# A change to a kernel

A Trainium2 kernel in Tile. Each change is traced through the code before it is run; then its result is given, and at the end why.

## The inputs

From the reference program:

~~~python
D_MODEL = 1024
BATCH = 1
SEQ = 256
DEPTH = 2
GRID_W = 64
CTX_LEN = 256
EPS = 1e-6
CONV_WIDTH = 512
CONV_K = 3
DA_HEADS = 4
DA_HEAD_DIM = 64
DA_V_DIM = 2 * DA_HEAD_DIM
DA_WIDTH = DA_HEADS * DA_V_DIM
EVEN_IN = 3 * CONV_WIDTH + 3 * DA_WIDTH
EVEN_MIX = CONV_WIDTH + DA_WIDTH
Q_BLOCK = 128
ROPE_BASE = 10000.0
LRU_WIDTH = 1024
LRU_BLOCKS = 8
LRU_BLOCK = LRU_WIDTH // LRU_BLOCKS
LRU_CONV_K = 4
LRU_C = 8.0
N_GROUPS = 4
EXPERTS_PER_GROUP = 4
N_EXPERTS = N_GROUPS * EXPERTS_PER_GROUP
D_EXPERT = 512
TOP_K = 2
N_EVEN = (DEPTH + 1) // 2
N_ODD = DEPTH // 2
kernel_name = "hybrid_conv_diffattn_rglru_hmoe_dit"
~~~

The reference program's inputs, by name, type and shape:

~~~text
x: float32 [1, 256, 1024]
c: float32 [1, 1024]
ctx: float32 [1, 256, 1024]
c_ctx: float32 [1024]
ada_w: float32 [2, 1024, 6144]
ada_b: float32 [2, 6144]
norm_mix: float32 [2, 1024]
norm_ffn: float32 [2, 1024]
ev_w_in: float32 [1, 1024, 3072]
ev_conv_w: float32 [1, 3, 512]
ev_conv_b: float32 [1, 512]
ev_q_norm: float32 [1, 64]
ev_k_norm: float32 [1, 64]
ev_lam_q1: float32 [1, 64]
ev_lam_k1: float32 [1, 64]
ev_lam_q2: float32 [1, 64]
ev_lam_k2: float32 [1, 64]
ev_sub_norm: float32 [1, 128]
ev_w_out: float32 [1, 1024, 1024]
od_w_in: float32 [1, 1024, 2048]
od_conv_w: float32 [1, 2, 4, 1024]
od_conv_b: float32 [1, 2, 1024]
od_w_a: float32 [1, 2, 8, 128, 128]
od_b_a: float32 [1, 2, 1024]
od_w_x: float32 [1, 2, 8, 128, 128]
od_b_x: float32 [1, 2, 1024]
od_lam: float32 [1, 2, 1024]
od_w_out: float32 [1, 1024, 1024]
moe_w_grp: float32 [2, 1024, 4]
moe_b_grp: float32 [2, 4]
moe_w_rt: float32 [2, 1024, 4, 4]
moe_b_rt: float32 [2, 4, 4]
moe_w_gate: float32 [2, 16, 1024, 512]
moe_w_up: float32 [2, 16, 1024, 512]
moe_w_down: float32 [2, 16, 512, 1024]
~~~

## The kernel

This version passes the check below. Parts that the changes do not touch are left out, as marked.

~~~python
import math
from collections import deque
from contextlib import ExitStack, nullcontext
import concourse.bass as bass
import concourse.tile as tile
from concourse import mybir
from concourse._compat import with_exitstack
F = mybir.dt.float32
R = mybir.dt.float32r
BF = mybir.dt.bfloat16
I32 = mybir.dt.int32
AF = mybir.ActivationFunctionType
ALU = mybir.AluOpType
AX = mybir.AxisListType.X
D = 1024
KD = 8
NT = 4
NU = 21
NP = 11
EPS = 1e-6
NE = 16
NL = 2
CAP0 = 128
CAP1 = 64
BIG = 4096
HEADS = 4
HD = 64
LAM0 = 0.8 - 0.6 * math.exp(-0.3 * 0)
@with_exitstack
def backbone(ctx: ExitStack, tc: tile.TileContext, a: dict, out: bass.AP):
    nc = tc.nc
    V, S, G, T = nc.vector, nc.scalar, nc.gpsimd, nc.tensor
    cst = ctx.enter_context(tc.tile_pool(name="cst", bufs=1))
    ps = ctx.enter_context(tc.tile_pool(name="ps", bufs=1, space=bass.MemoryType.PSUM))
    dr = ctx.enter_context(tc.tile_pool(name="dr", bufs=1, space=bass.MemoryType.DRAM))
    def view(t, shape, dt=F):
        n = math.prod(shape[1:])
        if dt != F:
            t = t.bitcast(dt)
        t = t[0:shape[0], 0:n]
        if len(shape) > 2:
            names = "abcd"[:len(shape) - 1]
            t = t.rearrange(f"p ({' '.join(names)}) -> p {' '.join(names)}", **dict(zip(names[1:], shape[2:])))
        return t
    class Ring:
        def __init__(self, pool, name, n, m):
            self.tiles = [pool.tile([128, m], F, name=f"{name}{i}") for i in range(n)]
            self.i = -1
        def next(self, shape, dt=F):
            self.i = (self.i + 1) % len(self.tiles)
            return view(self.tiles[self.i], shape, dt)
# ... lines 52 to 55 left out
    piece_turn = [0]
    def bank(shape, tag="a"):
        return (zs_ring if tag == "z" else as_ring).next(shape)
    def place(tag, n, shape, name, dt):
        m = n * 4 // mybir.dt.size(dt)
        return view(cst.tile([128, m], dt, name=name, tag=tag, bufs=1), shape)
    def piece(shape, name, dt=F):
        piece_turn[0] = (piece_turn[0] + 1) % NP
        return place(f"piece{piece_turn[0]}", 512, shape, name, dt)
    def unit(shape, name, dt=F):
        i = units.popleft()
        t = place(f"unit{i}", 2048, shape, name, dt)
        held[id(t)] = (t, i)
        return t
    def give(*vs):
        for v in vs:
            units.append(held.pop(id(v))[1])
    smalls = {}
    def small(shape, name, dt=F):
        key = (name, tuple(shape))
        if key not in smalls:
            smalls[key] = cst.tile(shape, dt, name=f"{name}_{len(smalls)}")
        return smalls[key]
# ... lines 79 to 81 left out
    def load_ahead(n=None):
        if n is not None:
            ahead[0] = n
        while todo and todo[0] and len(loaded) < ahead[0] and units:
            key, shape, src = todo.popleft()
            w = unit(shape, "w")
            nc.sync.dma_start(w, src)
            loaded.append((key, w))
    def resume(n):
        assert todo.popleft() is None
        load_ahead(n)
    def wtile(key):
        if not loaded:
            load_ahead(1)
        k, w = loaded.popleft()
        assert k == key, (k, key)
        load_ahead()
        return w
    def used(*ws):
        give(*ws)
        load_ahead()
    turn = [0]
    def lo_engine():
        turn[0] += 1
        return G if turn[0] % 6 == 0 else V
    def split(hi, lo, src, eng=None):
        S.activation(hi, src, AF.Copy)
        (eng or lo_engine()).tensor_sub(lo, src, hi.bitcast(F))
    def split_w(w):
        p = [unit(list(w.shape), "wsp", R) for _ in range(2)]
        c = w.shape[1] // 2
        for i in range(2):
            split(*[t[:, i * c:(i + 1) * c] for t in p], w[:, i * c:(i + 1) * c])
        used(w)
        return p
    final = [None]
    def mm3(o, l, r, start, stop):
        T.matmul(o, l[0], r[0], start=start, stop=False)
        T.matmul(o, l[0], r[1], start=False, stop=False)
        final[0] = T.matmul(o, l[1], r[0], start=False, stop=stop)
    def part(t, k):
        return [h[k // 4][:, k % 4] for h in t]
    def tokens_by(actT, key, nb):
        o = [bank([128, 512], "z") for _ in range(nb)]
        for k0 in range(0, KD, 4):
            p = split_w(wtile((*key, k0)))
            for kk in range(4):
                k = k0 + kk
                at = part(actT, k)
                for b in range(nb):
                    mm3(o[b], [t[:, b * 128:(b + 1) * 128] for t in at], [t[:, kk] for t in p], k == 0, k == KD - 1)
            give(*p)
        return o
    def split_cols(w, m, eng=None):
        p = unit([128, 2, KD, 128], "wsp", R)
        for k0 in (0, 4):
            split(p[:, 0, k0:k0 + 4], p[:, 1, k0:k0 + 4], w[:, k0:k0 + 4, m * 128:(m + 1) * 128], eng)
        return p
    def rows_by(actT, key, cols, between=lambda: None):
        w = wtile(key)
        o = None
        for m in range(2):
# ... lines 144 to 146 left out
            if m * cols % 512 == 0:
                o = bank([128, 512], "z")
            r = o[:, m * cols % 512:m * cols % 512 + cols]
            for k in range(KD):
                mm3(r, [p[:, i, k] for i in range(2)], [t[:, 0:cols] for t in part(actT, k)], k == 0, k == KD - 1)
                if k == 3:
                    between()
# ... lines 154 to 157 left out
    def evict(dst, src):
        evict_turn[0] += 1
        if evict_turn[0] % 2:
            S.activation(dst, src, AF.Copy)
        else:
            V.tensor_copy(dst, src)
    pi = piece([128, 128], "pi", I32)
    G.iota(pi, pattern=[[1, 128]], base=0, channel_multiplier=-1)
    ident = cst.tile([128, 128], F, name="ident")
    V.tensor_scalar(ident, pi, 0.0, None, op0=ALU.is_equal)
    before = cst.tile([128, 128], BF, name="before")
    V.tensor_scalar(before, pi, 0.0, None, op0=ALU.is_gt)
    ones_bf = cst.tile([128, 128], BF, name="ones_bf")
    V.memset(ones_bf, 1.0)
    io16 = cst.tile([128, 16], F, name="io16")
    G.iota(io16, pattern=[[1, 16]], base=0, channel_multiplier=0, allow_small_or_imprecise_dtypes=True)
    slot0 = cst.tile([128, 128], F, name="slot0")
    G.iota(slot0, pattern=[[1, 128]], base=0, channel_multiplier=0, allow_small_or_imprecise_dtypes=True)
    slot1 = cst.tile([128, 2, 64], F, name="slot1")
    G.iota(slot1, pattern=[[BIG, 2], [1, 64]], base=0, channel_multiplier=0, allow_small_or_imprecise_dtypes=True)
    fld = cst.tile([128, 2, NT, 3], F, name="fld")
    tok = cst.tile([128, NT], F, name="tok")
# ... lines 180 to 184 left out
    def load_x(s):
        n = ("x", "ctx")[s]
        xt[s] = unit([128, 2, D], "x" + n)
        nc.sync.dma_start(xt[s], a[n].rearrange("o (b p) d -> p (o b) d", p=128))
    def xb(b):
        return xt[b // 2][:, b % 2]
    cT = cst.tile([128, KD, 2], F, name="cT")
    nc.sync.dma_start(cT, a["cT"])
    normT = cst.tile([128, 2, KD], F, name="normT")
    nc.sync.dma_start(normT, a["normT"])
    def w_ada(l, g):
        todo.extend((("ada", l, g, k), [128, 2048], a["ada_w"][l, k * 128:(k + 1) * 128, g * 2048:(g + 1) * 2048])
                    for k in range(KD))
    def w_half(key, src):
        todo.extend(((*key, k0), [128, 4, 512], src[:, k0:k0 + 4]) for k0 in (0, 4))
    def w_rows(key, src):
        todo.append((key, [128, KD, 256], src))
    def w_first(l, es):
        for n in ("wg", "wu"):
            for k0 in (0, 4):
                todo.extend(((n, l, e, k0), [128, 4, 512], a[n][l, e][:, k0:k0 + 4]) for e in es)
    def w_second(l, es):
        for h in range(2):
            todo.extend((("wd", l, e, h), [128, 4, 512], a["wd"][l, e, h]) for e in es)
# ... lines 209 to 220 left out
    for e in range(NE):
        if e < NE - 1:
            w_first(0, [e + 1])
        w_second(0, [e])
    todo.append(None)
    for i in range(4):
        w_rows(("u", i), a["od_w_in"][4 + i])
        if i == 0:
            todo.extend((("wax", i), [128, 2, KD, 128], a["wax"][i]) for i in range(2))
    for i in range(4):
        w_rows(("y", i), a["od_w_in"][i])
    for k0 in (0, 4):
        todo.extend((("od_out", h, k0), [128, 4, 512], a["od_w_out"][h][:, k0:k0 + 4]) for h in range(2))
        if k0 == 0:
            w_ada(1, 2)
    w_first(1, [0, 1])
# ... lines 237 to 245 left out
    def constants():
        r = {}
        def load(n, shape, src, t=None):
            r[n] = cst.tile(shape, F, name=n) if t is None else view(t, shape)
            G.dma_start(r[n], src)
        def rows(n, m):
            return bass.AP(tensor=a[n].tensor, offset=a[n].offset, ap=[[0, 128], [1, m]])
# ... lines 253 to 263 left out
    sT = cst.tile([128, KD, 32], F, name="sT")
    V.memset(sT, 0.0)
    S.activation(sT[:, :, 0:2], cT, AF.Silu)
    mod, rows = {}, {}
    mods = deque(cst.tile([128, 512], F, name=f"mod{i}") for i in range(2))
    for t in mods:
        V.memset(t, 0.0)
    def ada(l, g, tag="z"):
        m = bank([128, 512], tag)
        r = mods[0]
        mods.rotate(-1)
        for s in range(2):
            G.dma_start(r[s::32], a["ada_b"][l, g * 2048:(g + 1) * 2048].rearrange("(j c) -> j c", j=4))
        if g == 2:
            gains = piece([64, 512], "gains")
            V.memset(gains, 0.0)
            for s in range(2):
                G.dma_start(gains[s::32], a["norm_ffn"][l].rearrange("(j c) -> j c", j=2))
        for k in range(KD):
            w = wtile(("ada", l, g, k))
            for j in range(4):
                T.matmul(m[32 * j:32 * j + 32], sT[:, k], w[:, j * 512:(j + 1) * 512],
                         start=(k == 0), stop=(k == KD - 1), tile_position=(0, 32 * j))
            used(w)
            if k < KD - 1:
                yield
        V.tensor_add(r, m, r)
        if g == 2:
            V.scalar_tensor_tensor(r[0:64], r[0:64], 1.0, gains, op0=ALU.add, op1=ALU.mult)
        mod[l, g] = r
        if g:
            rows[l, g] = dr.tile([2, 4, 512], F, name=f"rows{l}{g}")
            for s in range(2):
                nc.sync.dma_start(rows[l, g][s], r[s::32])
        yield
    def run(steps):
        for _ in steps:
            pass
    def mixer_scales(l):
        p = bank([128, 4, 128])
        for c in range(4):
            T.transpose(p[:, c], mod[l, 0][:, c * 128:(c + 1) * 128], ident)
        A = cst.tile([128, 2, KD], F, name=f"A{l}")
        B = cst.tile([128, 2, KD], F, name=f"B{l}")
        for s in range(2):
            for h in range(2):
                V.tensor_copy(B[:, s, 4 * h:4 * h + 4], p[:, :, 32 * h + s])
                V.scalar_tensor_tensor(A[:, s, 4 * h:4 * h + 4], p[:, :, 64 + 32 * h + s], 1.0,
                                       normT[:, l, 4 * h:4 * h + 4], op0=ALU.add, op1=ALU.mult)
        return A, B
    def row_tile(t, l, v, s):
        src = rows[l, v // 2][s, 2 * (v % 2):2 * (v % 2) + 2]
        nc.sync.dma_start(t, bass.AP(tensor=src.tensor, offset=src.offset, ap=[[0, 128], [1, D]]))
    def gate_rows(l, v, ns):
        t = unit([128, 2, D], "gates")
        for s in range(ns):
            row_tile(t[:, s], l, v, s)
        return t
    warmed = small([128, 1], "warmed")
    def warm(f, after=None):
        with tc.issue_after(after.ins) if after is not None else nullcontext():
            S.activation(warmed, ident[:, 0:1], f)
    def rsqrt(dst, ss, n, shape, tag=""):
        v = small(shape, "rs_v" + tag)
        V.tensor_scalar(v, ss, 1.0 / n, EPS, op0=ALU.mult, op1=ALU.add)
        y = small(shape, "rs_y" + tag)
        S.activation(y, v, AF.Sqrt)
        V.reciprocal(y, y)
        t = small(shape, "rs_t" + tag)
        V.tensor_mul(t, y, y)
        V.tensor_mul(t, t, v)
        V.tensor_scalar(t, t, -0.5, 1.5, op0=ALU.mult, op1=ALU.add)
        V.tensor_mul(dst, y, t)
    def normed_T(l, ready=lambda s: None):
        if l == 0:
            tiles = [[unit([128, 4, 512], "hT", R) for _ in range(2)] for _ in range(2)]
            hT = [[[t[:, :, s * 256:(s + 1) * 256] for t in h] for h in tiles] for s in range(2)]
        else:
            tiles = [[unit([128, KD, 256], "hT", R) for _ in range(2)] for _ in range(2)]
            hT = [[[t[:, 0:4], t[:, 4:8]] for t in pair] for pair in tiles]
        ss = small([128, NT], "ss")
        AB = None
        for s in range(2):
            ready(s)
            for b in (2 * s, 2 * s + 1):
                S.activation(piece([128, D], "sq", BF), xb(b), AF.Square, accum_out=ss[:, b:b + 1])
            r = small([128, 2], f"rstd{s}")
            rsqrt(r, ss[:, 2 * s:2 * s + 2], float(D), [128, 2], f"x{s}")
            xn = unit([128, 2, D], "xn")
            for b in range(2):
                V.tensor_scalar(xn[:, b], xb(2 * s + b), r[:, b:b + 1], None, op0=ALU.mult)
            if l == 0 or s == 1:
                give(xt[s])
            if AB is None:
                AB = mixer_scales(l)
            for k in range(0, KD, 2):
                p = bank([128, 2, 256])
                for i in range(2):
                    for b in range(2):
                        T.transpose(p[:, i, b * 128:(b + 1) * 128], xn[:, b, (k + i) * 128:(k + i + 1) * 128], ident)
                h = piece([128, 2, 256], "hk")
                A, B = [[t[:, s, k + i:k + i + 1] for i in range(2)] for t in AB]
                V.tensor_scalar(h[:, 0], p[:, 0], A[0], B[0], op0=ALU.mult, op1=ALU.add)
                S.activation(h[:, 1], p[:, 1], AF.Identity, scale=A[1], bias=B[1])
                split(*[t[k // 4][:, k % 4:k % 4 + 2] for t in hT[s]], h)
            give(xn)
        return tiles if l == 0 else (tiles, hT)
    def add_gated(b, h, y, g):
        hs = slice(h * 512, (h + 1) * 512)
        t = piece([128, 512], "gy")
        V.tensor_mul(t, y, g[:, hs])
        V.tensor_add(xb(b)[:, hs], xb(b)[:, hs], t)
    def out_proj(mixT, key, nb, gates):
        for h in range(2):
            ws = [split_w(wtile((key, h, k0))) for k0 in (0, 4)]
            for b in range(nb):
                y = bank([128, 512], "z")
                for k in range(KD):
                    mm3(y, [t[:, b * 128:(b + 1) * 128] for t in part(mixT, k)],
                        [t[:, k % 4] for t in ws[k // 4]], k == 0, k == KD - 1)
                add_gated(b, h, y, gates[:, b // 2])
            give(*ws[0], *ws[1])
    def even_mixer():
        lam = small([128, 4], "lam")
        pr = small([128, HD], "lpr")
        for i in range(2):
            V.scalar_tensor_tensor(pr, lamv[:, 2 * i], 1.0, lamv[:, 2 * i + 1], op0=ALU.mult, op1=ALU.mult,
                                   accum_out=lam[:, i:i + 1])
        S.activation(lam[:, 0:2], lam[:, 0:2], AF.Exp)
        V.tensor_sub(lam[:, 2:3], lam[:, 0:1], lam[:, 1:2])
        V.tensor_scalar(lam[:, 3:4], lam[:, 2:3], LAM0, -1.0, op0=ALU.add, op1=ALU.mult)
# ... lines 395 to 404 left out
        def heads(t, banks):
# ... lines 406 to 414 left out
            for b in range(NT):
# ... lines 416 to 418 left out
                if b < 2:
# ... lines 420 to 424 left out
                    V.tensor_add(t1, t1, t2.rearrange("p g i d -> p g (i d)"))
                else:
                    G.tensor_mul(t1, rw, qkg[:, t:t + 1].to_broadcast([128, 8, HD]))
                V.tensor_mul(rw, t1, rb)
            return raw
        def headsT(raw):
            tT = unit([128, HEADS, 512], "qT")
            for h in range(HEADS):
                p = bank([128, 512])
                for b in range(NT):
                    T.transpose(p[:, b * 128:(b + 1) * 128], raw[:, b, h * 128:(h + 1) * 128], ident)
                evict(tT[:, h], p)
            give(raw)
            return tT
# ... lines 439 to 448 left out
        def scores(h, b):
            nk = 512 if b < 2 else 256
            k0 = 512 - nk
            e = [piece([128, 512], "e") for _ in range(2)]
            mx = small([128, 8], f"mx{(h * NT + b) % 4}")
            sp = [bank([128, 512]) for _ in range(2)]
            for m in range(2):
                T.matmul(sp[m][:, 0:nk], qT[64 * m:64 * m + 64, h, b * 128:(b + 1) * 128],
                         kT[64 * m:64 * m + 64, h, k0:512], start=True, stop=True)
            for m in range(2):
                V.tensor_reduce(mx[:, m:m + 1], sp[m][:, 0:nk], axis=AX, op=ALU.max)
            V.tensor_scalar(mx[:, 2:4], mx[:, 0:2], -1.0 / 8.0, None, op0=ALU.mult)
            for m in range(2):
                S.activation(e[m][:, 0:nk], sp[m][:, 0:nk], AF.Exp, bias=mx[:, 2 + m:3 + m], scale=1.0 / 8.0,
                             accum_out=mx[:, 4 + m:5 + m])
            V.reciprocal(mx[:, 6:8], mx[:, 4:6])
            V.scalar_tensor_tensor(mx[:, 7:8], mx[:, 7:8], lam[:, 3:4], mx[:, 4:5], op0=ALU.mult, op1=ALU.mult)
            V.scalar_tensor_tensor(e[0][:, 0:nk], e[1][:, 0:nk], mx[:, 7:8], e[0][:, 0:nk], op0=ALU.mult, op1=ALU.add)
            return h, b, nk, e[0], mx, sp
        def values(st):
            h, b, nk, e, mx, (p, o) = st
            k0 = 512 - nk
            for c in range(nk // 128):
                T.transpose(p[:, c * 128:(c + 1) * 128], e[:, c * 128:(c + 1) * 128], ident)
            wT = piece([128, 512], "wT")
            S.activation(wT[:, 0:nk], p[:, 0:nk], AF.Copy)
            for c in range(nk // 128):
                T.matmul(o[:, 0:128], wT[:, c * 128:(c + 1) * 128], v[:, k0 // 128 + c, h * 128:(h + 1) * 128],
                         start=(c == 0), stop=(c == nk // 128 - 1))
            V.tensor_scalar(ob[:, b, h * 128:(h + 1) * 128], o[:, 0:128], mx[:, 6:7], None, op0=ALU.mult)
        def attention():
            st = None
            for h in range(HEADS):
                for b in range(NT):
                    nx = scores(h, b)
                    if st is not None:
                        values(st)
                    st = nx
                    yield
            values(st)
            yield
        att = attention()
        it = (o for i in range(6) for o in rows_by(hT, ("conv", i), 512, lambda: next(att, None)))
        for m in range(4):
            o = next(it)
# ... lines 494 to 505 left out
            if m in (1, 2):
                run(ada(0, m))
        next(it, None)
        run(ada(1, 0))
        run(att)
        give(*hT[0], *hT[1], qT, kT, v)
        mixT = [[unit([128, 4, 512], "mixT", R) for _ in range(2)] for _ in range(2)]
        for m in range(4):
            split(*part(mixT, m), outa[:, m])
        ss = small([128, NT, 4], "oss")
        for b in range(NT):
# ... lines 517 to 524 left out
        for h in range(HEADS):
            p = bank([128, 512])
            for b in range(NT):
                T.transpose(p[:, b * 128:(b + 1) * 128], ob[:, b, h * 128:(h + 1) * 128], ident)
            hi, lo = part(mixT, 4 + h)
            S.activation(hi, p, AF.Copy, scale=gs)
            V.scalar_tensor_tensor(lo, p, gs, hi.bitcast(F), op0=ALU.mult, op1=ALU.subtract)
        give(outa, ob)
        return mixT
    def moe_rows(l, ns):
        AB = []
        for s in range(ns):
            t = unit([128, 2, D], "AB")
            row_tile(t[:, 0], l, 4, s)
            row_tile(t[:, 1], l, 3, s)
            AB.append(t)
        return AB
    def moe_norm(l, nb, AB, fill=lambda: None):
        h2, ts = [], []
        lg = small([128, nb, 20], "lg")
        ss = small([128, NT], "ss2")
        def norm(b):
            if b % 2 == 0:
                ts.append(unit([128, 2, D], "h2"))
            j = piece([128, D], "sq", BF)
            S.activation(j, xb(b), AF.Square, accum_out=ss[:, b:b + 1])
            r = small([128, 1], f"rstd{b}")
            rsqrt(r, ss[:, b:b + 1], float(D), [128, 1], f"m{b}")
            h = ts[b // 2][:, b % 2]
            V.scalar_tensor_tensor(h, xb(b), r, AB[b // 2][:, 0], op0=ALU.mult, op1=ALU.mult)
            V.tensor_add(h, h, AB[b // 2][:, 1])
            h2.append(h)
        def logits(b):
            lp = bank([128, 20])
            for c0 in (0, 4):
                p = bank([128, 4, 128])
                for c in range(4):
                    T.transpose(p[:, c], h2[b][:, (c0 + c) * 128:(c0 + c + 1) * 128], ident)
                hT = piece([128, 4, 128], "h2T")
                evict(hT, p)
                for c in range(4):
                    T.matmul(lp, hT[:, c], wr[:, l, c0 + c], start=(c0 + c == 0), stop=(c0 + c == KD - 1))
            V.tensor_add(lg[:, b], lp, br[:, l])
# ... lines 568 to 575 left out
    def first_max(e, nb, oh, f, tag):
        m = small([128, nb], "fm_m" + tag)
        V.tensor_reduce(m, e, axis=AX, op=ALU.max)
        V.tensor_tensor(oh, e, m[:, :, None].to_broadcast([128, nb, 4]), op=ALU.is_lt)
        io4 = io16[:, None, 0:4].to_broadcast([128, nb, 4])
        V.scalar_tensor_tensor(oh, oh, 64.0, io4, op0=ALU.mult, op1=ALU.add)
        V.tensor_reduce(f, oh, axis=AX, op=ALU.min)
        V.tensor_tensor(oh, io4, f[:, :, None].to_broadcast([128, nb, 4]), op=ALU.is_equal)
        return m
    def route(nb, lg, cap):
        goh = small([128, nb, 4], "goh")
        gf = small([128, nb], "gf")
        gm = first_max(lg[:, :, 0:4], nb, goh, gf, "g")
        gx = small([128, nb, 4], "gx")
        V.tensor_tensor(gx, lg[:, :, 0:4], gm[:, :, None].to_broadcast([128, nb, 4]), op=ALU.subtract)
        S.activation(gx, gx, AF.Exp)
        psel = small([128, nb], "psel")
        V.tensor_reduce(psel, gx, axis=AX, op=ALU.add)
        V.reciprocal(psel, psel)
        es = small([128, nb, 4], "es")
        et = small([128, nb, 4, 4], "et")
        V.tensor_mul(et, lg[:, :, 4:20].rearrange("p b (g e) -> p b e g", g=4),
                     goh[:, :, None, :].to_broadcast([128, nb, 4, 4]))
        V.tensor_reduce(es, et, axis=AX, op=ALU.add)
        eoh = small([128, 2, nb, 4], "eoh")
        ef = small([128, 2, nb], "ef")
        m1 = first_max(es, nb, eoh[:, 0], ef[:, 0], "a")
        e2 = small([128, nb, 4], "e2")
        V.scalar_tensor_tensor(e2, eoh[:, 0], -1e30, es, op0=ALU.mult, op1=ALU.add)
        m2 = first_max(e2, nb, eoh[:, 1], ef[:, 1], "b")
        oh = small([128, 2, nb, 16], "oh")
        for i in range(2):
            V.tensor_mul(oh[:, i].rearrange("p b (g e) -> p b g e", g=4),
                         goh[:, :, :, None].to_broadcast([128, nb, 4, 4]),
                         eoh[:, i, :, None, :].to_broadcast([128, nb, 4, 4]))
        Mb = small([128, nb, 16], "Mb", BF)
        V.tensor_add(Mb, oh[:, 0], oh[:, 1])
        pp = bank([128, nb + 1, 16])
        for b in range(nb + 1):
            for c in range(min(b + 1, nb)):
                T.matmul(pp[:, b], before if c == b else ones_bf, Mb[:, c], start=(c == 0), stop=(c == min(b, nb - 1)))
        pos = small([128, 2, nb], "pos")
        tmp = small([128, 2, nb, 16], "rtmp")
        V.tensor_mul(tmp, oh, pp[:, None, 0:nb].to_broadcast([128, 2, nb, 16]))
        V.tensor_reduce(pos, tmp, axis=AX, op=ALU.add)
        w = small([128, 2, nb], "wsel")
        d = small([128, nb], "wd")
        V.tensor_sub(d, m2, m1)
        S.activation(d, d, AF.Exp)
        dn = small([128, nb], "wdn")
        V.tensor_scalar(dn, d, 1.0, None, op0=ALU.add)
        V.reciprocal(dn, dn)
        V.tensor_mul(w[:, 0], dn, psel)
        V.tensor_mul(w[:, 1], w[:, 0], d)
        key = small([128, 2, nb], "key")
        V.scalar_tensor_tensor(key, gf[:, None].to_broadcast([128, 2, nb]), 4.0, ef, op0=ALU.mult, op1=ALU.add)
        V.scalar_tensor_tensor(key, key, float(BIG), pos, op0=ALU.mult, op1=ALU.add)
        mc = small([128, 1], "mc")
        V.tensor_reduce(mc, pp[:, nb], axis=AX, op=ALU.max)
        over = small([128, 4], "over")
        V.tensor_scalar(over, slot0[:, 0:4], 128.0, float(cap), op0=ALU.mult, op1=ALU.add)
        V.tensor_scalar(over, over, mc, None, op0=ALU.is_lt)
        nr = small([128, 1], "nr")
        V.tensor_reduce(nr, over, axis=AX, op=ALU.add)
        nri = small([128, 1], "nri", I32)
        V.tensor_copy(nri, nr)
        return oh, pos, key, w, nri
    def put_parts(dst, p):
        if isinstance(dst, tuple):
            S.activation(dst[0], p, AF.Copy)
            V.tensor_sub(dst[1], p, dst[0].bitcast(F))
        else:
            evict(dst, p)
    def sliced(dst, c):
        return tuple(d[:, c] for d in dst) if isinstance(dst, tuple) else dst[:, c]
    def transposed(dst, src, nk):
        n = min(nk, 4)
        for c0 in range(0, nk, n):
            p = bank([128, n, 128])
            for c in range(n):
                T.transpose(p[:, c], src[:, (c0 + c) * 128:(c0 + c + 1) * 128], ident)
            put_parts(sliced(dst, slice(c0, c0 + n)), p)
        return dst
    def slots_by(actT, srcs, nk, done=used):
        o = bank([128, 512])
        n = 128 // len(srcs)
        for k0 in range(0, nk, 4):
            ws = [get(k0) for get in srcs]
            for k in range(4):
                for i, w in enumerate(ws):
                    T.matmul(o[i * n:(i + 1) * n], actT[:, k0 + k, i * n:(i + 1) * n], w[:, k],
                             start=(k0 + k == 0), stop=(k0 + k == nk - 1))
            done(*ws)
        return o
    silu = [None]
    def act_of(gp, up, gate=None):
        s = piece([128, 512], "silu")
        silu[0] = S.activation(s, gp, AF.Silu)
        t = piece([128, 512], "act")
        if gate is None:
            V.tensor_mul(t, up, s)
        else:
            V.scalar_tensor_tensor(t, up, gate, s, op0=ALU.mult, op1=ALU.mult)
        return t
    def down(t, y, srcs, done=used):
        actT = transposed(piece([128, 4, 128], "actT"), t, 4)
        for h in range(2):
            evict(y[:, h * 512:(h + 1) * 512], slots_by(actT, [s[h] for s in srcs], 4, done))
    def wget(n, l, e):
        return lambda k0: wtile((n, l, e, k0))
    def dget(l, e):
        return [lambda k0, h=h: wtile(("wd", l, e, h)) for h in range(2)]
    def slots_of(key, w, nb, target, off):
        Sl = piece([128, nb, 128], "Sl")
        Sw = piece([128, nb, 128], "Sw")
        ts = piece([128, 4, 128], "St")
        for b in range(nb):
            t = ts[:, b]
            V.tensor_scalar(Sl[:, b], target, key[:, 0, b:b + 1], off, op0=ALU.subtract, op1=ALU.is_equal)
            V.tensor_scalar(t, target, key[:, 1, b:b + 1], off, op0=ALU.subtract, op1=ALU.is_equal)
            V.tensor_scalar(Sw[:, b], Sl[:, b], w[:, 0, b:b + 1], None, op0=ALU.mult)
            V.scalar_tensor_tensor(Sw[:, b], t, w[:, 1, b:b + 1], Sw[:, b], op0=ALU.mult, op1=ALU.add)
            V.tensor_add(Sl[:, b], Sl[:, b], t)
        return Sl, Sw
    def gather_slots(hgT, h2, Sl):
        for c0 in range(0, KD, 4):
            p = bank([128, 4, 128])
            for c in range(4):
                k = c0 + c
                for b, h in enumerate(h2):
                    T.matmul(p[:, c], h[:, k * 128:(k + 1) * 128], Sl[:, b], start=(b == 0), stop=(b == len(h2) - 1))
            put_parts(sliced(hgT, slice(c0, c0 + 4)), p)
    def spill_rounds(l, cap, h2, key, w, nri, hy, buf, z=None):
        n = nc.values_load(nri[0:1, 0:1], min_val=0, max_val=4, skip_runtime_bounds_check_because="a sum of four compares")
        nb = len(h2)
        def keep(*ws):
            pass
        with tc.If(n > 0):
            more = unit([128, 2, D], "buf")
            buf = [view(t.rearrange("p a b -> p (a b)"), [128, 4, 512]) for t in (buf, more)]
            gates = gate_rows(l, 5, nb // 2)
            hgT, y = hy[:, 0].rearrange("p (k n) -> p k n", k=KD), hy[:, 1]
            turn = [0]
            if z is not None:
                V.memset(y, 0.0)
                for b in range(2 * NT):
                    G.dma_start(z[b * 128:(b + 1) * 128], y)
            cur = small([128, 128], "cur")
            V.tensor_scalar(cur, slot0, float(cap), None, op0=ALU.add)
            with tc.For_i(0, n, 1):
                with tc.For_i(0, NE, 1) as e:
                    def dyn(src):
                        def get(k0):
                            turn[0] += 1
                            t = buf[turn[0] % 2]
                            nc.sync.dma_start(t, src.rearrange("o p k f -> (o p) k f")[:, k0:k0 + 4])
                            return t
                        return get
                    Sl, Sw = slots_of(key, w, nb, cur, 0.0)
                    SwT = transposed(piece([128, nb, 128], "SwT"), Sw.rearrange("p b n -> p (b n)"), nb)
                    gather_slots(hgT, h2, Sl)
                    t = act_of(*[slots_by(hgT, [dyn(a[m][l, bass.ds(e, 1)])], KD, keep) for m in ("wg", "wu")])
                    down(t, y, [[dyn(a["wd"][l, bass.ds(e, 1), h]) for h in range(2)]], keep)
                    for b in range(nb):
                        for h in range(2):
                            o = bank([128, 512])
                            T.matmul(o, SwT[:, b], y[:, h * 512:(h + 1) * 512], start=True, stop=True)
                            add_gated(b, h, o, gates[:, b // 2])
                    V.tensor_scalar(cur, cur, float(BIG), None, op0=ALU.add)
                V.tensor_scalar(cur, cur, 128.0 - NE * BIG, None, op0=ALU.add)
            give(more, gates)
    def moe0(AB):
        steps = ada(1, 1)
        h2, ts, lg = moe_norm(0, NT, AB, lambda: [next(steps, None) for _ in range(2)])
        load_ahead(12)
        h2d = dr.tile([NT * 128, D], F, name="h2d")
# ... lines 752 to 758 left out
        V.tensor_mul(of, oh.rearrange("p i b e -> p (i b) e")[:, :, :, None].to_broadcast([128, 2 * NT, NE, 3]),
                     fld.rearrange("p i b f -> p (i b) f")[:, :, None, :].to_broadcast([128, 2 * NT, NE, 3]))
        tp = bank([128, NE, 3])
        for i in range(2):
            at = piece([128, NT, 128], "at")
# ... lines 764 to 775 left out
        z = dr.tile([2 * NT * 128, D], F, name="z")
# ... lines 777 to 779 left out
        def put(e, i):
            st = G.indirect_dma_start(
                out=z, out_offset=bass.IndirectOffsetOnAxis(ap=tid[:, e, 1:2], axis=0),
                in_=ys[:, i], in_offset=None, bounds_check=2 * NT * 128 - 1, oob_is_err=False)
            for q in puts:
                tc.declare_no_dep(st.ins, q.ins, reason="rows of other tokens")
            puts.append(st)
        def fetch(e):
            G.indirect_dma_start(out=hg[:, e % 2], out_offset=None, in_=h2d,
                                 in_offset=bass.IndirectOffsetOnAxis(ap=tid[:, e, 0:1], axis=0),
                                 bounds_check=NT * 128 - 1, oob_is_err=False)
# ... lines 791 to 796 left out
        def first(e):
            hgT = unit([128, 2, KD, 128], "hgT", R)
            parts = (hgT[:, 0], hgT[:, 1])
            if e == 0:
                gather_slots(parts, h2, own)
                give(*ts)
            else:
                transposed(parts, hg[:, e % 2], KD)
            hT = [[hgT[:, i, 0:4], hgT[:, i, 4:8]] for i in range(2)]
            o = [tokens_by(hT, (n, 0, e), 1)[0] for n in ("wg", "wu")]
            give(hgT)
            return act_of(*o, tg[:, e:e + 1])
        def second(e, t):
            at = (piece([128, 4, 128], "actT", R), piece([128, 4, 128], "actT", R))
            transposed(at, t, 4)
            for h in range(2):
                p = split_w(wtile(("wd", 0, e, h)))
                o = bank([128, 512])
                for k in range(4):
                    mm3(o, [a[:, k] for a in at], [a[:, k] for a in p], k == 0, k == 3)
                give(*p)
                hs = slice(h * 512, (h + 1) * 512)
                if e < NE - NL:
                    evict(ys[:, e % 2, hs], o)
                else:
                    y = yl[e - NE + NL]
                    put_parts((y[:, 0, hs], y[:, 1, hs]), o)
# ... lines 824 to 831 left out
        for e in range(NE):
            t2 = first(e + 1) if e + 1 < NE else None
            if e < NE - 3:
                fetch(e + 3)
# ... lines 836 to 839 left out
            if e == NE - NL - 1:
                yl = [unit([128, 2, D], "yl", R) for _ in range(NL)]
        warm(AF.Sqrt, silu[0])
        give(hg, ys)
        gates = gate_rows(0, 5, 2)
        own = unit([128, NL, NT, 128], "own", R)
        for j in range(NL):
            for b in range(NT):
                V.tensor_scalar(own[:, j, b], slot0, last[:, j, b:b + 1], None, op0=ALU.is_equal)
        zt = z.rearrange("(i b p) d -> i b p d", i=2, p=128)
        for b in range(NT):
            zb = unit([128, 2, D], "zb")
            for i in range(2):
                nc.sync.dma_start(zb[:, i], zt[i, b])
            G.tensor_add(zb[:, 0], zb[:, 0], zb[:, 1])
            V.tensor_mul(zb[:, 0], zb[:, 0], gates[:, b // 2])
            V.tensor_add(xb(b), xb(b), zb[:, 0])
            give(zb)
        resume(1)
        def ready(s):
            for b in (2 * s, 2 * s + 1):
                for h in range(2):
                    p = bank([128, 512], "az"[s])
                    for n in range(2 * NL):
                        T.matmul(p, own[:, n // 2, b], yl[n // 2][:, n % 2, h * 512:(h + 1) * 512],
                                 start=(n == 0), stop=(n == 2 * NL - 1))
                    add_gated(b, h, p, gates[:, s])
            if s == 1:
                give(gates, own, *yl)
        return ready
    def moe1(AB):
        nb = 2
        load_ahead(13)
        h2, ts, lg = moe_norm(1, nb, AB)
        oh, pos, key, w, nri = route(nb, lg, CAP1)
        ys = unit([128, 2, D], "ys")
        hgTs = unit([128, 2, D], "hgT")
        spill_rounds(1, CAP1, h2, key, w, nri, ys, hgTs)
        warm(AF.Silu)
        hgTs = hgTs.rearrange("p i (k n) -> p i k n", k=KD)
        acc = [[bank([128, 512], "z") for _ in range(2)] for _ in range(nb)]
        def first(pr):
            e = 2 * pr
            Sl, Sw = slots_of(key, w, nb, slot1.rearrange("p a b -> p (a b)"), -float(e * BIG))
            hgT = hgTs[:, pr % 2]
            gather_slots(hgT, h2, Sl)
            SwT = transposed(piece([128, nb, 128], "SwT"), Sw.rearrange("p b n -> p (b n)"), nb)
            return SwT, act_of(*[slots_by(hgT, [wget(n, 1, e + i) for i in range(2)], KD) for n in ("wg", "wu")])
        def second(pr, st):
            e = 2 * pr
            SwT, t = st
            y = ys[:, pr % 2]
            down(t, y, [dget(1, e + i) for i in range(2)])
            for b in range(nb):
                for h in range(2):
                    T.matmul(acc[b][h], SwT[:, b], y[:, h * 512:(h + 1) * 512], start=(pr == 0), stop=(pr == 7))
        st = first(0)
        for pr in range(NE // 2):
            st2 = first(pr + 1) if pr < 7 else None
            second(pr, st)
            st = st2
        gates = gate_rows(1, 5, 1)
        for b in range(nb):
            for h in range(2):
                add_gated(b, h, acc[b][h], gates[:, 0])
    def decay_rates():
        cl = cst.tile([128, 2, KD, 4], F, name="cl")
        lam = ocw[:, :, :, 7]
        t0, t1, t2, t3 = (cl[:, :, :, i] for i in range(4))
        V.tensor_scalar(t0, lam, -1.0, 0.0, op0=ALU.mult, op1=ALU.max)
        V.tensor_scalar(t1, lam, 0.0, 2.0, op0=ALU.min, op1=ALU.mult)
        V.tensor_sub(t1, t1, lam)
        S.activation(t1, t1, AF.Exp)
        V.tensor_scalar(t2, t1, 2.0, None, op0=ALU.add)
        t4 = small([128, 2, KD], "sp4")
# ... lines 915 to 923 left out
        V.scalar_tensor_tensor(t0, t3, 2.0, t0, op0=ALU.mult, op1=ALU.add)
        V.tensor_scalar(t1, t0, -8.0, None, op0=ALU.mult)
        V.tensor_scalar(t2, t0, 8.0, None, op0=ALU.mult)
        return cl
    def odd_mixer(ready):
        cl = decay_rates()
        w = wtile(("u", 0))
        wz = [split_cols(w, m, G) for m in range(2)]
        give(w)
# ... lines 933 to 936 left out
        items = [(way, d) for way in range(2) for d in range(2)]
        us, st, H = {}, {}, {}
        last = []
        def table(*args, **kw):
            with tc.issue_after(last.pop().ins) if last else nullcontext():
                last.append(S.activation(*args, **kw))
        def z(i):
            if i % 2 == 0:
                us[i // 2] = unit([128, 2, 2, 2, 256], "u")
            u = us[i // 2][:, i % 2]
            if i == 0:
                ps = wz
            else:
                w = wtile(("u", i))
                ps = [split_cols(w, m) for m in range(2)]
                used(w)
            o = [bank([128, 2, 256], "z") for _ in range(2)]
            for m, s in ((0, 0), (1, 0), (0, 1), (1, 1)) if i == 0 else ((0, 0), (0, 1), (1, 0), (1, 1)):
                for k in range(KD):
                    mm3(o[m][:, s], [ps[m][:, n, k] for n in range(2)], part(hT[s], k), k == 0, k == KD - 1)
                if s == 1:
                    give(ps[m])
                    V.tensor_copy(u[:, m, 1], o[m][:, 0])
                    S.activation(u[:, m, 0], o[m][:, 1], AF.Copy)
        def conv(i):
            uc = unit([128, 4, 512], "uc")
            for n, (way, d) in enumerate(items):
                f = 2 * i + d
                c = uc[:, n].rearrange("p (s n) -> p s n", s=2)
                src = us[i // 2][:, i % 2, d]
                if way:
                    src = src[:, :, ::-1]
                for j in range(4):
                    tap = ocw[:, way, f, (j if way else 3 - j):(j if way else 3 - j) + 1]
                    if j == 0:
                        G.tensor_scalar(c, src, tap, ocw[:, way, f, 4:5], op0=ALU.mult, op1=ALU.add)
                    else:
                        V.scalar_tensor_tensor(c[:, :, j:256], src[:, :, 0:256 - j], tap, c[:, :, j:256],
                                               op0=ALU.mult, op1=ALU.add)
            if i % 2:
                give(us[i // 2])
            st[i] = [uc]
        def gate(i):
            uc = st[i][0]
            rr = unit([128, 4, 512], "rr")
            st[i].append(rr)
            for n, (way, d) in enumerate(items):
                f = 2 * i + d
                ii = piece([128, 512], "ii")
                for g, (dst, bi) in enumerate(((rr[:, n], 5), (ii, 6))):
                    p = bank([128, 512])
                    T.matmul(p, wax[g][:, way, f], uc[:, n], start=True, stop=True)
                    table(dst, p, AF.Sigmoid, bias=ocw[:, way, f, bi:bi + 1])
                G.tensor_mul(uc[:, n], uc[:, n], ii)
        def scan(pair, between=lambda: None):
            each = [(i, n, way, 2 * i + d) for i in pair for n, (way, d) in enumerate(items)]
            for i in pair:
                st[i].append(unit([128, 4, 512], "b"))
            for i, n, way, f in each:
                uc, rr, b = st[i]
                table(b[:, n], rr[:, n], AF.Tanh, scale=cl[:, way, f, 2:3])
            between()
            for i, n, way, f in each:
                uc, rr, b = st[i]
                table(rr[:, n], rr[:, n], AF.Exp, scale=cl[:, way, f, 1:2])
                e2 = piece([128, 512], "e2")
                (V if n % 2 else G).tensor_mul(e2, rr[:, n], rr[:, n])
                V.scalar_tensor_tensor(b[:, n], e2, 1.0, b[:, n], op0=ALU.add, op1=ALU.mult)
            h0 = {}
            for i, n, way, f in each:
                uc, rr, b = st[i]
                table(b[:, n], b[:, n], AF.Sqrt)
                V.tensor_mul(uc[:, n], uc[:, n], b[:, n])
                h = piece([128, 512], "hs")
                V.tensor_tensor_scan(h, rr[:, n], uc[:, n], 0.0, op0=ALU.mult, op1=ALU.add)
                if way == 0:
                    h0[f] = h
                else:
                    H[f] = b[:, f % 2, 0:256]
                    V.tensor_add(H[f], h0[f][:, 256:512], h[:, 256:512][:, ::-1])
            for i in pair:
                give(*st[i][0 if i else 1:2])
        ys = []
        def yrows(i):
            ys.extend(rows_by(hT[0], ("y", i), 256))
        def gelu(fs):
            for f in fs:
                table(gy[:, f], ys[f], AF.Gelu_apprx_tanh)
        z(0)
        wax.extend(wtile(("wax", i)) for i in range(2))
        conv(0)
        z(1)
        conv(1)
        gate(0)
        z(2)
        gate(1)
        conv(2)
        scan((0, 1))
        z(3)
        give(*tiles[1])
        gate(2)
        conv(3)
        gate(3)
        give(*wax)
        for i in range(4):
            yrows(i)
        give(*tiles[0])
        load_ahead(5)
        gy = st[0][0].rearrange("p a (b n) -> p (a b) n", n=256)
        scan((2, 3), lambda: gelu(range(4)))
        gelu(range(4, 8))
        warm(AF.Sqrt, last[-1])
        ws0 = [split_w(wtile(("od_out", h, 0))) for h in range(2)]
        run(ada(1, 2, "a"))
        g1 = gate_rows(1, 2, 1)
        AB = moe_rows(1, 1)
        mixp = [unit([128, 2, 4, 256], "mixT", R) for _ in range(2)]
        mixT = [[t[:, i] for i in range(2)] for t in mixp]
        for d in range(KD):
            V.tensor_mul(gy[:, d], gy[:, d], H[d])
            split(*part(mixT, d), gy[:, d])
        give(st[0][0], *[st[i][2] for i in range(4)])
        load_ahead(9)
        y = [[bank([128, 512], "z") for _ in range(2)] for _ in range(2)]
        for k0 in (0, 4):
            for h in range(2):
                ws = split_w(wtile(("od_out", h, k0))) if k0 else ws0[h]
                for k in range(k0, k0 + 4):
                    for b in range(2):
                        mm3(y[b][h], [t[:, b * 128:(b + 1) * 128] for t in part(mixT, k)],
                            [t[:, k % 4] for t in ws], k == 0, k == KD - 1)
                give(*ws)
        give(*mixp)
        for b in range(2):
            for h in range(2):
                add_gated(b, h, y[b][h], g1[:, 0])
        give(g1)
        return AB
    steps = ada(0, 0)
    run(steps)
    consts = constants()
    rope, lamv, qkg, subT = (consts[n] for n in ("rope", "lamv", "qkg", "subT"))
    ecw, ocw, wr, br = (consts[n] for n in ("ecw", "ocw", "wr", "br"))
    mixT = even_mixer()
    load_ahead(6)
    for s in range(2):
        load_x(s)
    g1 = gate_rows(0, 2, 2)
    AB = moe_rows(0, 2)
    out_proj(mixT, "ev_out", NT, g1)
    give(*mixT[0], *mixT[1], g1)
    ready = moe0(AB)
    moe1(odd_mixer(ready))
    nc.sync.dma_start(out.rearrange("o (b p) d -> p (o b) d", p=128), xt[0])
_OUTS = [((1, 256, 1024), "float32")]
def _layout(i):
    import numpy as np
    def kp(w):
        *lead, n, f = w.shape
        w = w.reshape(*lead, n // 128, 128, f)
        return np.swapaxes(w, -3, -2)
    def halves(w):
        w = kp(w)
        return np.moveaxis(w.reshape(*w.shape[:-1], 2, 512), -2, -4)
    def vec(v):
        v = v.reshape(*v.shape[:-1], v.shape[-1] // 128, 128)
        return np.moveaxis(v, -1, 0)
    w_in = i["ev_w_in"][0]
    qkv = kp(np.stack([w_in[:, 1536 + 512 * t:2048 + 512 * t] for t in range(3)]))
    conv = np.concatenate([w_in[:, 512 * t + 128 * m:512 * t + 128 * m + 128] for m in range(4) for t in (2, 1, 0)], 1)
    conv = kp(np.stack(np.split(conv, 6, 1)))
    n = 256
    inv = np.float32(10000.0) ** (-np.arange(16, dtype=np.float32) / np.float32(16))
# ... lines 1110 to 1118 left out
    return {
# ... lines 1120 to 1132 left out
        "ev_w_out": halves(i["ev_w_out"][0]),
        "od_w_in": kp(np.stack(np.split(od_in, 8, 1))),
        "wax": np.stack([i["od_w_a"][0], i["od_w_x"][0]]).transpose(0, 3, 1, 2, 4),
        "od_w_out": halves(i["od_w_out"][0]),
        "wg": kp(i["moe_w_gate"]), "wu": kp(i["moe_w_up"]), "wd": halves(i["moe_w_down"]),
    }
def kernel(**inputs):
# ... lines 1140 to 1146 left out
    for name, v in _layout({k: _np.asarray(v) for k, v in inputs.items()}).items():
        v = _np.ascontiguousarray(v)
        arrays[f"in_{name}_dram"] = v
        args[name] = nc.dram_tensor(f"in_{name}_dram", v.shape, _mybir.dt.from_np(v.dtype), kind="ExternalInput").ap()
    shape, dtype = _OUTS[0]
    out = nc.dram_tensor("out_0_dram", shape, _mybir.dt.from_np(_np.dtype(dtype)), kind="ExternalOutput").ap()
    with _tile.TileContext(nc) as tc:
        backbone(tc, args, out)
    r = _run(nc, [arrays], core_ids=[0])
    return r.results[0]["out_0_dram"]
~~~

## The check

Each version is built for the chip and then run in the instruction-level simulator with its race detector on. The run must end, and the outputs must be finite and agree with the reference within bounds. A version can fail by a data race, a semaphore race, a deadlock, NaN or inf, wrong values, a read of memory that it has not written, or a refusal by the build. The simulator fills memory that was never written with NaN and refuses most reads of bytes that still belong to an earlier tile. Tile gives a tile its slot at its first write; tiles of one tag take their slots in the order in which the code first writes them, while other ready work may be reordered; a deadlock over slots is found when the kernel is built. The race detector takes semaphore waits and drains, with what follows from them, as order. Queue order serves between TensorE's matmuls and transposes, except in the row-tile case below; on another engine it does not order a compute instruction's write after an earlier compute instruction's read, whatever the distance. It also counts as data races, when nothing orders them, two engines on one PSUM bank and 32-partition quadrant, reads included; two matmuls from different row tiles of one tiling mode into one bank and quadrant; and two Pool instructions in which different Q7 cores both read or both write the same 16 partitions, the cores being counted from each operand's start partition. A wait on an engine's compute instruction covers its earlier compute instructions. Most reads of SBUF or PSUM bytes last written under another tensor's name are refused, padding included.

## Change 1, to the kernel above

~~~diff
--- before.py
+++ after.py
@@ -320,8 +320,8 @@
             row_tile(t[:, s], l, v, s)
         return t
     warmed = small([128, 1], "warmed")
-    def warm(f, after=None):
-        with tc.issue_after(after.ins) if after is not None else nullcontext():
+    def warm(f, after):
+        with tc.issue_after(after.ins):
             S.activation(warmed, ident[:, 0:1], f)
     def rsqrt(dst, ss, n, shape, tag=""):
         v = small(shape, "rs_v" + tag)
@@ -621,7 +621,7 @@
         w = small([128, 2, nb], "wsel")
         d = small([128, nb], "wd")
         V.tensor_sub(d, m2, m1)
-        S.activation(d, d, AF.Exp)
+        warm(AF.Silu, S.activation(d, d, AF.Exp))
         dn = small([128, nb], "wdn")
         V.tensor_scalar(dn, d, 1.0, None, op0=ALU.add)
         V.reciprocal(dn, dn)
@@ -875,7 +875,6 @@
         ys = unit([128, 2, D], "ys")
         hgTs = unit([128, 2, D], "hgT")
         spill_rounds(1, CAP1, h2, key, w, nri, ys, hgTs)
-        warm(AF.Silu)
         hgTs = hgTs.rearrange("p i (k n) -> p i k n", k=KD)
         acc = [[bank([128, 512], "z") for _ in range(2)] for _ in range(nb)]
         def first(pr):
@@ -988,10 +987,11 @@
                     T.matmul(p, wax[g][:, way, f], uc[:, n], start=True, stop=True)
                     table(dst, p, AF.Sigmoid, bias=ocw[:, way, f, bi:bi + 1])
                 G.tensor_mul(uc[:, n], uc[:, n], ii)
+        def factors(pair):
+            for i in pair:
+                st[i].append(unit([128, 4, 512], "b"))
         def scan(pair, between=lambda: None):
             each = [(i, n, way, 2 * i + d) for i in pair for n, (way, d) in enumerate(items)]
-            for i in pair:
-                st[i].append(unit([128, 4, 512], "b"))
             for i, n, way, f in each:
                 uc, rr, b = st[i]
                 table(b[:, n], rr[:, n], AF.Tanh, scale=cl[:, way, f, 2:3])
@@ -1031,41 +1031,45 @@
         z(2)
         gate(1)
         conv(2)
+        factors((0, 1))
         scan((0, 1))
         z(3)
         give(*tiles[1])
         gate(2)
         conv(3)
         gate(3)
+        factors((2, 3))
         give(*wax)
         for i in range(4):
             yrows(i)
         give(*tiles[0])
         load_ahead(5)
         gy = st[0][0].rearrange("p a (b n) -> p (a b) n", n=256)
-        scan((2, 3), lambda: gelu(range(4)))
-        gelu(range(4, 8))
+        y = [[bank([128, 512]) for _ in range(2)] for _ in range(2)]
+        mixp = [unit([128, 2, 4, 256], "mixT", R) for _ in range(2)]
+        mixT = [[t[:, i] for i in range(2)] for t in mixp]
+        def mix(fs):
+            gelu(fs)
+            for d in fs:
+                V.tensor_mul(gy[:, d], gy[:, d], H[d])
+                split(*part(mixT, d), gy[:, d])
+        def outs(k0, order):
+            ws = [split_w(wtile(("od_out", h, k0))) for h in range(2)]
+            for h, b in order:
+                for k in range(k0, k0 + 4):
+                    mm3(y[b][h], [t[:, b * 128:(b + 1) * 128] for t in part(mixT, k)],
+                        [t[:, k % 4] for t in ws[h]], k == 0, k == KD - 1)
+            give(*ws[0], *ws[1])
+        scan((2, 3), lambda: mix(range(4)))
+        outs(0, ((0, 0), (0, 1), (1, 0), (1, 1)))
+        mix(range(4, 8))
+        give(st[0][0], *[st[i][2] for i in range(4)])
         warm(AF.Sqrt, last[-1])
-        ws0 = [split_w(wtile(("od_out", h, 0))) for h in range(2)]
-        run(ada(1, 2, "a"))
+        run(ada(1, 2))
         g1 = gate_rows(1, 2, 1)
         AB = moe_rows(1, 1)
-        mixp = [unit([128, 2, 4, 256], "mixT", R) for _ in range(2)]
-        mixT = [[t[:, i] for i in range(2)] for t in mixp]
-        for d in range(KD):
-            V.tensor_mul(gy[:, d], gy[:, d], H[d])
-            split(*part(mixT, d), gy[:, d])
-        give(st[0][0], *[st[i][2] for i in range(4)])
         load_ahead(9)
-        y = [[bank([128, 512], "z") for _ in range(2)] for _ in range(2)]
-        for k0 in (0, 4):
-            for h in range(2):
-                ws = split_w(wtile(("od_out", h, k0))) if k0 else ws0[h]
-                for k in range(k0, k0 + 4):
-                    for b in range(2):
-                        mm3(y[b][h], [t[:, b * 128:(b + 1) * 128] for t in part(mixT, k)],
-                            [t[:, k % 4] for t in ws], k == 0, k == KD - 1)
-                give(*ws)
+        outs(4, ((0, 0), (1, 0), (0, 1), (1, 1)))
         give(*mixp)
         for b in range(2):
             for h in range(2):
~~~

### Trace

1. The hunks in order.
 - `warm` now requires `after`. It touches `warmed` [128,1] and `ident`.
 - `route` wraps the Exp of `d` in `warm(AF.Silu, ...)`, so one more ScalarE write of `warmed` per call.
 - `moe1` loses its `warm(AF.Silu)` after `spill_rounds`.
 - `factors` takes the `b` units out of `scan`. For pair (2, 3) they are popped before `give(*wax)` and `yrows`.
 - `y` moves from four "z" banks to four "a" banks. `mixp` (two units) is popped before `scan((2, 3))`.
 - `mix` joins gelu, multiplication by `H` and split. `outs(k0, order)` does half the projection per call.
 - `ada(1, 2)` moves from tag "a" to "z".

2. `warm`. Printed calls are `warm(AF.Sqrt, silu[0])`, `warm(AF.Sqrt, last[-1])` and the new one, all with two arguments; an unprinted one-argument call cannot be judged. `S.activation` returns an object with `.ins`, since `table` already uses `last.pop().ins`. `nullcontext` is still imported for `table`. The added edge runs from the Exp to a later ScalarE instruction, so it points forward.

3. Neighbours of the added activation. It writes `warmed`, which nothing reads, and reads `ident`, written at the start. The neighbours are the Exp on `d` and later activations on other tiles. Successive writes of `warmed` go through one tile, whose WAW dependence Tile tracks. Does the removed `warm` carry a wait anyone relied on? Its only output was `warmed`; nothing downstream used it. The Trainium skill's ScalarE page says a function's table load is placed by the compiler before the activation that needs it, so moving a warm-up cannot change a value.

4. `factors` and indices. `gate(i)` appends `rr`, so `st[i]` is `[uc, rr]` before `factors`. For (0, 1) it runs after `gate(1)`; for (2, 3) after `gate(3)`. Index 2 is then `b`, and `uc, rr, b = st[i]` unpacks three. `give(*st[i][0 if i else 1:2])` still gives only `rr` for i = 0 and `uc, rr` otherwise, so `st[0][0]` survives for `gy`.

5. Units, NU = 21. Held at `factors((2, 3))`: `xt[0]` 1, `tiles[0]` 2, `wax` 2, `st[0][0]` 1, `b` of 0 and 1 2, `uc`/`rr` of 2 and 3 4, the new `b` 2: 14, plus L loaded weights. L depends on `ahead`, possibly set in left-out lines 933 to 936. Can it be bounded? At the unchanged `factors((0, 1))` point: `xt[0]` 1, tiles 4, `wax` 2, `uc0`, `rr0`, `uc1`, `rr1`, `uc2` 5, `us[1]` 1, `b` 2: 15 + L. That fits in 21 in the passing code. At `used(w)` in `z(2)` only 13 units besides weights were held, so loading reached min(ahead, 8). Hence ahead is at most 6, and 14 + 6 = 20 fits.

6. `yrows` with two more units held: after `give(*wax)` 12, plus `w`, plus up to 6 ahead, plus at most one split per m (two): 21. The split lines of `rows_by` are left out, but its printed loop has only two values of m. Two splits held together still fit.

7. After `give(*tiles[0])` 10 remain; `load_ahead(5)` makes 15; `mixp` 17. `scan((2, 3))` pops none and gives 4: 13. `outs(0)`: first wtile with refill 14, split 16, used 15; second 16, 18, 17; give gives 13. Then five units return: 8. `g1` and `AB` make 10, `load_ahead(9)` 14. `outs(4)` peaks at 19. No empty `popleft`.

8. Weight order. The queue holds `("od_out", 0, 0)`, `("od_out", 1, 0)`, then `w_ada(1, 2)`, then `("od_out", 0, 4)`, `("od_out", 1, 4)`. The code takes `outs(0)` h = 0, 1, then `ada(1, 2)`, then `outs(4)` h = 0, 1. `assert k == key` holds.

9. PSUM rings. Their sizes sit in left-out lines, but `scores` for the next block runs before `values(st)`, keeping 2 + 2 "a" banks, and `acc` keeps four "z" banks. Eight banks exist, so each ring has four. `y` therefore covers all "a" banks. Does any "a" bank get taken before `add_gated`? `scan`, `mix`, `split_w`, `gate_rows` and `moe_rows` call no `bank`, and `ada(1, 2)` now defaults to "z". Had it stayed on "a" it would have struck `y[0][0]`; the changed tag closes that.

10. The "z" side. `ys` fills four "z" banks, one per `rows_by` call, two 256-column halves each. The next "z" request is `ada(1, 2)`, after `mix(range(4, 8))` has issued every gelu read in the code. The ring tiles are persistent, so Tile makes the first `ada` matmul wait for the ScalarE reads of the bank it takes.

11. Accumulation across the gap. Each `y[b][h]` has its own bank. `outs(0)` starts with `k == 0`; `outs(4)` runs k = 4 to 7 without start and stops at k = 7. The Trainium skill's PSUM page says a first_mm clears the bits of its own 2 KiB bank on the quadrants written. The only other matmuls between the halves are `ada`'s, in a "z" bank, so the partial sums stay. The k order per group is as before.

12. `mix(range(4))` inside `between`: who wrote `H[0..3]`? `scan((0, 1))`, with f = 2i + d, into `st[0][2]` and `st[1][2]`, not given until after the second `mix`. `gy[:, d]` is written by gelu before the multiply, over `uc0`, whose last readers were in `scan((0, 1))`. The Gelu sits between Tanh and Exp in the `table` chain, as before.

13. `mix(range(4, 8))` runs after the whole second scan, so `H[4..7]` exist. The two halves write `mixp[*][:, 0]` and `[:, 1]`. `outs(0)` reads only `k // 4 = 0`, all written by d = 0..3; `outs(4)` reads the rest. Hence no unwritten read.

14. Engines in `split`: `lo_engine` may choose GpSimd, and `gy`, `mixT` and weights are all SBUF. The altered call order shifts which call goes to GpSimd but gives it no PSUM operand.

15. Pieces and slots. `mix` and `outs` take no piece, so the `h0`/`hs` rotation over 11 is unchanged. Each early-popped `b` or `mixp` has its slot number to itself until given, and the former owner's accesses all stand earlier in the code. All edges, `issue_after` included, run forward; no slot cycle follows.

16. Results after the mixer: `rows[1, 1]` and `rows[1, 2]` exist before `gate_rows` and `moe_rows`, and `y` is fully stopped before `add_gated`. The riskiest new access is the partial sum in the "a" banks kept open across `ada(1, 2)`, closed by `run(ada(1, 2))` taking a "z" bank. Next is the unit count at `yrows`, bounded in step 6. The forecast is a pass, with residual doubt from left-out lines.

Verdict before the run: it passes the check (chance of passing: 86 in 100).

### Result

The version passed the check.

## Why change 1 passed

A near version read memory that it had not written, or went out of bounds:

~~~text
RuntimeError: Attempt to read data for sbuf tensor b_5939 (id: 820) accessed memory that's potentially conflicting with
  - w_5103 (line 61, id: 742)
~~~

From that version to this one:

~~~diff
--- before.py
+++ after.py
@@ -1038,6 +1038,6 @@
         gate(2)
         conv(3)
+        gate(3)
         factors((2, 3))
-        gate(3)
         give(*wax)
         for i in range(4):
~~~

The easiest place to break is the order of the entries in `st[i]`. `gate(i)` ends its set-up with `st[i].append(rr)`, and `factors` does `st[i].append(unit([128, 4, 512], "b"))`. `scan` takes them by position, `uc, rr, b = st[i]`. In the passing version `gate(3)` stands before `factors((2, 3))`, so `st[3]` is `[uc, rr, b]`.

The near version called `factors((2, 3))` first, which makes `st[3]` `[uc, b, rr]`. `scan` then read the "b" unit under the name `rr`. For i = 3 its first use is `table(b[:, n], rr[:, n], AF.Tanh, ...)`, which reads a tile that nothing had written. The message fits: a read of `b_5939` met bytes still belonging to `w_5103`, a weight that had held that unit. The Tanh is the likely reader, as the message names tensors and no instruction. `st[2]` was in order in both versions, since `gate(2)` precedes `factors`.

The deciding rule, that an unwritten tile may as a rule not be read, comes from the stated check and the message; the positional order comes from the code. Before the change, `scan` appended "b" itself, after both gates, which protected the order. The near fault on a chip was not run; by the code it would feed stale bytes into the Tanh.

The trace in hindsight. The forecast was right. Step 4 decided it: it placed `factors` "after `gate(3)`" and checked that the unpack gives `uc, rr, b`. Step 7's "makes 15" assumes at most five loaded weights there; step 5 allows six, which would give 16, yet the later peaks of 18 and 19 stay within 21. Steps 6 and 9 rested on left-out lines of `rows_by` and the ring sizes, and step 5 on an unseen `ahead`; the pass shows that the units and banks suffice in the simulator. Step 16 named the open "a" banks as the main risk, although the list order is where the near version broke.

To carry over. When a change moves an append out of the function that later unpacks a list by position, write out the list for every index at each call site and check that each name still binds to the tile that was written.
